# A change to a kernel

A Trainium2 kernel in raw Bass for eight cores. Each change is traced through the code before it is run; then its result is given, and at the end why.

## The inputs

From the reference program:

~~~python
D_MODEL = 1024
BATCH = 1
SEQ = 512
DEPTH = 1
MEM_LEN = 256
EPS = 1e-6
ROPE_THETA = 10000.0
HG_HEADS = 4
HG_DK = 128
HG_DV = 128
HG_WIDTH = HG_HEADS * HG_DK
HG_CHUNK = 64
DSA_HEADS = 8
DSA_Q_LORA = 256
DSA_KV_LORA = 128
DSA_NOPE = 64
DSA_ROPE = 32
DSA_VDIM = 64
DSA_WIDTH = DSA_HEADS * DSA_VDIM
IDX_HEADS = 8
IDX_DIM = 64
TOPK_MAX = 256
Q_BLOCK = 128
MEM_HEADS = 4
MEM_DH = 128
MEM_WIDTH = MEM_HEADS * MEM_DH
D_FF = 4 * D_MODEL
N_BRANCH = 3
IN_SPLITS = (HG_WIDTH, HG_WIDTH, HG_WIDTH, HG_WIDTH,
             DSA_Q_LORA, DSA_KV_LORA, DSA_ROPE, IDX_DIM, IDX_HEADS,
             MEM_WIDTH,
             N_BRANCH * D_MODEL)
IN_WIDTH = sum(IN_SPLITS)
kernel_name = 'hybrid_hgrn2_dsa_memxattn_block'
_drawn_inputs = setup_inputs
def setup_inputs(seed: int = 0) -> dict:
    key = jax.random.key(seed)
    ks = jax.random.split(key, 32)
    f32 = jnp.float32
    def nrm(k, shape, fan_in):
        return jax.random.normal(k, shape, f32) * fan_in ** -0.5
    def gain(k, shape):
        return 1.0 + 0.05 * jax.random.normal(k, shape, f32)
    L = DEPTH
    return {
        'x': jax.random.normal(ks[0], (BATCH, SEQ, D_MODEL), f32),
        'mem': jax.random.normal(ks[1], (BATCH, MEM_LEN, D_MODEL), f32),
        'attn_norm_w': gain(ks[2], (L, D_MODEL)),
        'w_in': nrm(ks[3], (L, D_MODEL, IN_WIDTH), D_MODEL),
        'hgrn_lower_bounds': 0.5 * jax.random.normal(ks[4], (L + 1, HG_WIDTH), f32),
        'hgrn_out_norm_w': gain(ks[5], (L, HG_WIDTH)),
        'dsa_q_norm_w': gain(ks[6], (L, DSA_Q_LORA)),
        'dsa_kv_norm_w': gain(ks[7], (L, DSA_KV_LORA)),
        'dsa_kidx_norm_w': gain(ks[8], (L, IDX_DIM)),
        'dsa_w_uq': nrm(ks[9], (L, DSA_Q_LORA, DSA_HEADS, DSA_NOPE), DSA_Q_LORA),
        'dsa_w_qr': nrm(ks[10], (L, DSA_Q_LORA, DSA_HEADS, DSA_ROPE), DSA_Q_LORA),
        'dsa_w_uk': nrm(ks[11], (L, DSA_HEADS, DSA_NOPE, DSA_KV_LORA), DSA_NOPE),
        'dsa_w_uv': nrm(ks[12], (L, DSA_HEADS, DSA_KV_LORA, DSA_VDIM), DSA_KV_LORA),
        'dsa_w_qidx': nrm(ks[13], (L, DSA_Q_LORA, IDX_HEADS, IDX_DIM), DSA_Q_LORA),
        'mem_norm_w': gain(ks[14], (L, D_MODEL)),
        'w_mem_kv': nrm(ks[15], (L, D_MODEL, 2 * MEM_WIDTH), D_MODEL),
        'w_br_hgrn': nrm(ks[16], (L, HG_WIDTH, D_MODEL), HG_WIDTH),
        'w_br_dsa': nrm(ks[17], (L, DSA_WIDTH, D_MODEL), DSA_WIDTH),
        'w_br_mem': nrm(ks[18], (L, MEM_WIDTH, D_MODEL), MEM_WIDTH),
        'w_out': nrm(ks[19], (L, D_MODEL, D_MODEL), D_MODEL),
        'mlp_norm_w': gain(ks[20], (L, D_MODEL)),
        'w_mlp_up': nrm(ks[21], (L, D_MODEL, D_FF), D_MODEL),
        'w_mlp_down': nrm(ks[22], (L, D_FF, D_MODEL), D_FF),
        'final_norm_w': gain(ks[23], (D_MODEL,)),
    }
def setup_inputs(seed=0):
    import zlib
    import numpy as np
    out = dict(_drawn_inputs(seed))
    spreads = {}
    factors = {'hgrn_out_norm_w': 15.557,
     'dsa_q_norm_w': 3.111,
     'dsa_kv_norm_w': 5.195,
     'dsa_kidx_norm_w': 3.577,
     'mem_norm_w': 8.0,
     'mlp_norm_w': 3.957}
    for name, (base, spread) in spreads.items():
        noise = np.random.default_rng([zlib.crc32(name.encode()), seed]).standard_normal(out[name].shape)
        drawn = base * np.exp(spread * noise) if base else spread * noise
        out[name] = __import__('jax').numpy.asarray(drawn.astype(out[name].dtype))
    for name, factor in factors.items():
        out[name] = (out[name] * factor).astype(out[name].dtype)
    return out
~~~

## The kernel

This version passes the check below. Parts that the changes do not touch are left out, as marked.

~~~python
from contextlib import ExitStack
import numpy as np
from concourse import mybir
CORES = 8
P = 128
D = 1024
T = 512
M = 256
Q = T // CORES
KT, TT, MT = D // P, T // P, M // P
EPS = 1e-6
H = 4
HP = H // 2
LEVELS = [32, 16, 8, 4, 2, 1]
NL = len(LEVELS)
DH = 8
JH = DH // 2
NOPE, ROPE, VD, LAT, QL, IDX = 64, 32, 64, 128, 256, 64
# ... lines 19 to 27 left out
NEG = -1.0e30
TAKEN = -3.0e38
GROUPS = 4
# ... lines 31 to 37 stand in the diff
             ("sm", 1, 0), ("rs",), ("sm", 1, 1), ("gate", 2, 2), ("hf", 1, 0), ("gate", 2, 3), ("cqT",), ("hf", 1, 1),
             ("ckvT",), ("proj",), ("kiT",), ("krT",), ("gate", 0, 0), ("gate", 0, 1), ("mms",), ("qiT",), ("qrT",),
# ... lines 40 to 53 left out
UNITS_OF = {"sm": 1, "hf": 1, "proj": 2, "km": 1, "vm": 1, "mq": 2, "hqg": 1, "hv": 1, "gate": 1, "br": 2,
# ... lines 55 to 61 left out
ROWS_OF_HALVES = (0, 1, 4, 5, 2, 3, 6, 7)
SIDES = ("left", "right")
BY_HALVES = (("br", 1), ("out",))
WITHIN = {("br", 2): [("ob",), ("br", 2)], ("br", 1): [("br", 1, "left"), ("mgT", "left"), ("br", 1, "right")],
# ... lines 66 to 72 stand in the diff
SAME_BANK = {("rs",): ("ms",)}
def banks_of(step):
    name, at = step[0], step[1:]
    if name in SPREAD_OVER_TWO:
        return [(name, t) for t in range(SPREAD_OVER_TWO[name])] if not any(at) else []
    if step in WITHIN:
        return WITHIN[step]
    if step in BY_HALVES:
# ... lines 81 to 97 left out
        return max(i for i, step in enumerate(PE_ORDER) if step[0] == name)
    if name in ("pv", "down"):
        return max(i for i, step in enumerate(PE_ORDER) if step[0] == name)
# ... lines 101 to 107 left out
    for at, step in enumerate(PE_ORDER):
        for n, key in enumerate(banks_of(step)):
# ... lines 110 to 117 left out
    name, at = step[0], step[1:]
# ... lines 119 to 129 left out
def unit_table():
    units, first, counted = [], {}, 0
    for step in PE_ORDER:
        if step[0] in IN_SIDES and step[2] == 1:
# ... lines 134 to 138 left out
        first[step] = len(units)
# ... lines 140 to 155 left out
def split_table(units):
    halves, counted = [], 0
    for n, (step, _, signal) in enumerate(units):
        if step[0] in ("hf", "km"):
            halves += [(n, 0, ("full", banks_of(step)[0])), (n, 1, signal)]
        elif step[0] in SPLIT:
# ... lines 162 to 168 stand in the diff
    UNITS, FIRST = unit_table()
    HALVES = split_table(UNITS)
    top = [-(-nc.sbuf_base // 32) * 32]
    def region(size):
        at = top[0]
        top[0] += -(-size // 32) * 32
        return at
    def place(name, shape, at=None, dt=f32):
        size = int(np.prod(shape[1:])) * 4
        return nc.alloc_sbuf_tensor_at(name, shape, dt, offset=region(size) if at is None else at)
    RING_AT = [region(UNIT * 4) for _ in range(SLOTS)]
    HI_AT = region(UNIT * 4)
    w_hi = [place(f"w_hi{n}", [P, UNIT // 2], HI_AT + n * UNIT * 2, r32) for n in range(2)]
    w_hi01 = place("w_hi01", [P, UNIT], HI_AT, r32)
# ... lines 183 to 189 stand in the diff
    col = place("col", [P, N_COLS])
    stat = place("stat", [P, 192])
    XH_AT, XL_AT = region(16384), region(16384)
# ... lines 193 to 198 stand in the diff
    k = place("k", [P, H, T], XS_AT + 8192)
    kdT = place("kdT", [P, TT, H * P], XS_AT + 8192)
    prob = place("prob", [P, JH, T], XS_AT)
# ... lines 202 to 232 left out
    QX_AT = region(6656)
# ... lines 234 to 236 left out
    qn = place("qn", [P, JH * NOPE], QX_AT + 5632)
    uk = place("uk", [P, DH // 2 * LAT], QX_AT)
# ... lines 239 to 250 stand in the diff
    mP = place("mP", [P, HP, M], RELU_AT + 2048)
    olatT = place("olatT", [P, JH * P], RELU_AT)
    final_row = place("final_row", [Q + 1, N], RELU_AT + 2048)
# ... lines 254 to 259 stand in the diff
    GLA_AT, HG_AT = region(8192), region(5120)
    sq = place("sq", [P, 4, T], GLA_AT)
# ... lines 262 to 276 left out
    h1 = place("h1", [P, N], HG_AT)
# ... lines 278 to 303 left out
    slot_of, before = [], []
    for n, (step, _, signal) in enumerate(UNITS):
# ... lines 306 to 315 left out
    ident, fold = cst[:, 0:P], cst[:, P:2 * P]
    st = [0]
    def stats(n):
        st[0] += n
        return stat[:, st[0] - n:st[0]]
# ... lines 321 to 330 left out
    w_raw, w_idx = stats(DH), stats(JH)
    m_max, m_nb, m_sum, m_inv = stats(HP), stats(HP), stats(HP), stats(HP)
# ... lines 333 to 339 stand in the diff
    def half(h, per):
        return slice(Q * (h // per), Q * (h // per) + Q)
    ctx = ExitStack()
    with ctx:
        bank = [ctx.enter_context(nc.psum_tensor(f"bank{n}", [P, N], f32)) for n in range(BANKS)]
        def sem(name):
            return ctx.enter_context(nc.semaphore(name))
        bank_full = [sem(f"bank_full{n}") for n in range(BANKS)]
        bank_taken = [sem(f"bank_taken{n}") for n in range(BANKS)]
        slot_in = [sem(f"slot_in{s}") for s in range(len(slots))]
        unit_used, half_used, first_hi_made, first_lo_made, hi_made, sm_lo_made, split_done = (
            sem("unit_used"), sem("half_used"), sem("first_hi_made"), sem("first_lo_made"), sem("hi_made"),
            sem("sm_lo_made"), sem("split_done"))
# ... lines 353 to 361 stand in the diff
        m_squared, m_added, m_summed, m_rstd, mn_lo_made = (
            sem("m_squared"), sem("m_added"), sem("m_summed"), sem("m_rstd"), sem("mn_lo_made"))
        lb_diff, lb_exp, lb_ready = sem("lb_diff"), sem("lb_exp"), sem("lb_ready")
        s_squared, s_mean, s_rstd = sem("s_squared"), sem("s_mean"), sem("s_rstd")
        lat_normed, keys_roped, cq_normed = sem("lat_normed"), sem("keys_roped"), sem("cq_normed")
        q_roped, relu_used = sem("q_roped"), sem("relu_used")
        f_ready, log_f_ready, summed, decayed, kd_ready = (
            sem("f_ready"), sem("log_f_ready"), sem("summed"), sem("decayed"), sem("kd_ready"))
        lev_diff, lev_exp, lev_ready, A_ready, qd_ready = (
            sem("lev_diff"), sem("lev_exp"), sem("lev_ready"), sem("A_ready"), sem("qd_ready"))
# ... lines 372 to 382 stand in the diff
        def taken(e, key):
# ... lines 384 to 393 left out
        def half_parts(n):
            at, side, _ = HALVES[n]
            width = WIDTH_OF.get(UNITS[at][0][0], UNIT) // 2
            cs = slice(side * width, (side + 1) * width)
# ... lines 398 to 400 left out
        def first_parts(k0, k1):
            cs = slice(k0 * 2 * P, k1 * 2 * P)
            return slots[slot_of[0]][:, cs], w_hi01[:, cs], w_lo[slot_of[0]][:, cs]
        def bank_of(key):
            return bank[TURN[key][0]]
        def take(instruction, key):
            instruction.then_inc(bank_taken[TURN[key][0]], 1)
        block = ctx.enter_context(nc.Block())
        @block.sync
        def _(sp):
            def block_of(n, c0, c1):
                return slots[slot_of[n]][:, c0:c1], stream[n][c0 * P:c1 * P].rearrange("(p c) -> p c", p=P)
            def load(n):
# ... lines 414 to 417 left out
                if n == len(UNITS) - 1:
                    sp.dma_start(*block_of(n, 0, at)).then_inc(last_half_in, 16)
                sp.dma_start(*block_of(n, at, width)).then_inc(slot_in[slot_of[n]], 16)
            sp.dma_start(col[:], cols).then_inc(first_in, 16)
            for c, (kind, k0, k1) in enumerate(FRONT):
                if kind == "x":
                    sp.dma_start(xr[:, k0:k1, :], x[k0 * P * T:k1 * P * T].rearrange("(p k t) -> p k t", p=P, t=T)).then_inc(
                        front_in[c], 16)
                else:
                    sp.dma_start(*block_of(0, k0 * 2 * P, k1 * 2 * P)).then_inc(front_in[c], 16)
            for n in range(1, len(UNITS)):
# ... lines 429 to 453 stand in the diff
                load(n)
            sp.wait_ge(res_ready, 2)
            sp.dma_start(out, res[:]).then_inc(stored, 16)
            sp.wait_ge(stored, 16)
        @block.gpsimd
        def _(pool):
# ... lines 460 to 465 left out
            def split(count):
                for n in range(halves_split[0], halves_split[0] + count):
                    whole, hi, lo = half_parts(n)
                    pool.wait_ge(hi_made, n - 1)
                    pool.tensor_tensor(lo, whole, hi.bitcast(f32), ALU.subtract).then_inc(split_done, 1)
                halves_split[0] += count
            def rsqrt(rs, ms):
                return pool.tensor_tensor(rs, ms, minus_half[:, 0:rs.shape[-1]], ALU.pow)
            def gates_of_forgetting(h):
                pool.wait_ge(forget_made, h + 1)
                pool.tensor_scalar(b[:, h, :], k[:, h, :], c1[:, h:h + 1], c0[:, h:h + 1], ALU.mult,
                                   ALU.add).then_inc(f_ready, 1)
# ... lines 478 to 483 stand in the diff
            pool.tensor_tensor(xq[:], x_hi[:, :, 0:Q].bitcast(f32), x_lo[:, :, 0:Q].bitcast(f32), ALU.add).then_inc(xq_made, 1)
            split(1)
            taken(pool, ("ms",))
            rsqrt(x_rs, x_ms).then_inc(x_rstd, 1)
# ... lines 488 to 492 left out
            rsqrt(s_rs, s_ms).then_inc(s_rstd, 1)
# ... lines 494 to 497 left out
            rsqrt(m_rs, m_ms).then_inc(m_rstd, 1)
            split(1)
            pool.wait_ge(decayed, 1)
            for h in range(H):
                link(pool.memset(b[:, h, 0:Q], 0.0))
                pool.tensor_tensor(b[:, h, Q:T], b[:, h, Q:T], k[:, h, Q:T], ALU.mult).then_inc(kd_ready, 1)
            split(8)
# ... lines 505 to 515 stand in the diff
                n, _, before_, _ = TURN[key]
# ... lines 517 to 544 left out
            def packed(step, key, lhs, width, at=0, ks=2, units=None, first=0, total=None, ready=(), ahead={}):
                units = UNITS_OF[step[0]] if units is None else units
                total = units * ks if total is None else total
                for n in range(units):
# ... lines 549 to 553 left out
                    for kk in range(ks):
                        kx = first + n * ks + kk
                        for side in range(2):
                            ws = (kk * 2 + side) * width
# ... lines 558 to 567 stand in the diff
                        if not right and n in ready:
                            taken(pe, ready[n])
                        w = weights(step, n)
                        for kk in range(2):
# ... lines 572 to 578 stand in the diff
                        filled(last, key)
# ... lines 580 to 590 left out
            def merged_half(n):
                pe.wait_ge(merged_ready, n + 1)
                transposes(("mgT", SIDES[n]), blocks(merged, 4)[2 * n:2 * n + 2])
            def h1_half(n):
                taken(pe, ("out", SIDES[n]))
                transposes(("hT", SIDES[n]), blocks(h1, 4)[2 * n:2 * n + 2])
            def sparse_out():
                taken(pe, ("pv",))
                pe.wait_ge(uv_in, 16)
# ... lines 600 to 611 left out
            for step in PE_ORDER:
                name, at = step[0], step[1:]
                if name in SPREAD_OVER_TWO:
# ... lines 615 to 618 left out
                    for kk in range(per):
                        kx = (at[0] * 2 + at[1]) * per + kk
                        for t, key in enumerate(keys):
# ... lines 622 to 625 left out
                            last = three(bank_of(key)[:, c:width], hi[:, kx, t * P:(t + 1) * P], lo[:, kx, t * P:(t + 1) * P],
                                         h_part[:, ws], l_part[:, ws], kx == 0, kx == KT - 1)
                            if kx == KT - 1 and t < len(keys) - 1:
# ... lines 629 to 635 stand in the diff
                    sums_of_squares(step, m_summed, 1, msum, MT)
# ... lines 637 to 657 left out
                elif name in ("hf", "km"):
                    if step == ("km", 0, 0):
                        pe.wait_ge(mn_lo_made, KT)
# ... lines 661 to 703 left out
                elif name == "sc":
# ... lines 705 to 708 left out
                    rs_, cs = slice(at[0] % 2 * IDX, (at[0] % 2 + 1) * IDX), slice(at[0] // 2 * P, (at[0] // 2 + 1) * P)
# ... lines 710 to 810 left out
                elif name == "br":
                    if at[0] == 1:
                        taken(pe, ("ob",))
                        lhs = lambda kk: obT[:, kk, :]
                    else:
                        taken(pe, ("oaT",) if at[0] == 0 else ("ocT",))
                        src = oaT if at[0] == 0 else ocT
                        lhs = lambda kk, src=src: src[:, own(kk)]
# ... lines 819 to 836 left out
                elif name == "pv":
# ... lines 838 to 841 left out
                    for t in range(TT):
                        last = pe.matmul(bank_of(("pv",))[:, j * P:(j + 1) * P], lat[:, t, 0:LAT],
                                         probT[:, j, t * P:(t + 1) * P], start=t == 0, stop=t == TT - 1)
# ... lines 845 to 852 stand in the diff
                    free(step)
                    packed(step, step, lambda kk: of_rows(hT, kk), N, ready={2: ("hT", "right")},
                           ahead={} if at[0] else {1: lambda: h1_half(1)})
                elif name == "hss":
                    pe.wait_ge(fold_made, 2)
                    pe.wait_ge(h_squared, 1)
                    free(step)
                    filled(pe.matmul(bank_of(step)[:, 0:1], fold, h_ss, start=True, stop=True), step)
                elif name == "yss":
                    free(step)
                    for right in range(2):
                        pe.wait_ge(y_squared, right + 1)
                        last = pe.matmul(bank_of(step)[:, 0:1], fold, y_ss[:, right:right + 1], start=not right, stop=right == 1)
                    filled(last, step)
                elif name == "fin":
                    pe.wait_ge(one_set, 1)
                    pe.wait_ge(final_in, 16)
# ... lines 870 to 878 left out
                elif name == "down":
# ... lines 880 to 885 left out
                    for n in range(UNITS_OF["down"]):
                        if step == LAST:
                            right, k0 = n // 2, n % 2 * 4
# ... lines 889 to 910 left out
        def _(act):
# ... lines 912 to 919 left out
            def split(n):
# ... lines 921 to 932 left out
                act.activation(hi, whole, ACT.Copy).then_inc(hi_made, 1)
# ... lines 934 to 937 left out
            act.wait_ge(first_in, 16)
            for c, (kind, k0, k1) in enumerate(FRONT):
                act.wait_ge(front_in[c], 16)
                if kind == "w":
                    whole, hi, _ = first_parts(k0, k1)
                    act.activation(hi, whole, ACT.Copy).then_inc(first_hi_made, 1)
                else:
                    for kk in range(k0, k1):
                        act.activation(x_hi[:, kk, :], xr[:, kk, :], ACT.Copy,
                                       scale=col[:, V_ATTN + kk:V_ATTN + kk + 1]).then_inc(x_hi_made, 1)
            for kk in range(KT):
                if kk % 4 == 0:
                    split(2 + kk // 4)
# ... lines 951 to 956 stand in the diff
            split(7)
# ... lines 958 to 989 left out
            act.wait_ge(mem_in, 16)
# ... lines 991 to 1001 left out
            copy(ckvT[:], ("ckvT",), scale=col[:, V_KV:V_KV + 1])
# ... lines 1003 to 1008 stand in the diff
            split(8)
# ... lines 1010 to 1024 left out
            act.activation(eb[:], bo[:], ACT.Exp).then_inc(decayed, 1)
            copy(m_rb[:], ("mrs",), bank_of(("mrs",))[:, 0:M])
# ... lines 1027 to 1034 stand in the diff
            link(act.activation(tg[:], bank_of(("hqg",))[:, HP * P:2 * HP * P], ACT.Tanh, scale=x_rh))
            link(act.activation(hg[:], bank_of(("hqg",))[:, HP * P:2 * HP * P], ACT.Copy, scale=x_rq))
# ... lines 1037 to 1042 left out
            for kk in range(KT):
                act.activation(mn_hi[:, kk, :], memr[:, kk, :], ACT.Copy,
                               scale=col[:, V_MEM + kk:V_MEM + kk + 1]).then_inc(mn_hi_made, 1)
            copy(S[:], ("S",))
            taken(act, ("hv", 0))
            act.activation(v_odd[Q:P, :].rearrange("p (i c) -> p i c", c=P),
# ... lines 1049 to 1056 stand in the diff
            split(15)
            for j in range(HP):
# ... lines 1059 to 1090 left out
            for n, side in enumerate(SIDES):
                cs = slice(n * N // 2, (n + 1) * N // 2)
# ... lines 1093 to 1108 left out
            for right, side in enumerate(SIDES):
                cs = slice(right * N // 2, (right + 1) * N // 2)
                taken(act, ("down", side))
                act.activation(gated[:, cs], h1[:, cs], ACT.Square, scale=D ** -0.5,
                               accum_out=y_ss[:, right:right + 1]).then_inc(y_squared, 1)
            act.wait_ge(y_rstd, 1)
            act.wait_ge(weighed, 1)
            act.activation(res[:, N // 2:N], res[:, N // 2:N], ACT.Copy, scale=y_rs).then_inc(res_ready, 1)
        @block.vector
        def _(dve):
# ... lines 1119 to 1125 left out
            dve.wait_ge(first_in, 16)
            a0, a1 = col[:, V_LB:V_LB + H], col[:, V_LB + H:V_LB + 2 * H]
# ... lines 1128 to 1133 stand in the diff
                    dve.wait_ge(x_summed, kk - 1)
                dve.tensor_tensor(xsum[:], sq[:, 0, :] if kk == 1 else xsum[:], sq[:, kk % 4, :],
                                  ALU.add).then_inc(x_summed, 1)
            pieces = 0
            for kind, k0, k1 in FRONT:
                if kind == "w":
# ... lines 1140 to 1142 left out
                    dve.tensor_tensor(lo, whole, hi.bitcast(f32), ALU.subtract).then_inc(first_lo_made, 1)
                else:
                    for kk in range(k0, k1):
                        dve.wait_ge(x_hi_made, kk + 1)
                        dve.scalar_tensor_tensor(x_lo[:, kk, :], xr[:, kk, :], col[:, V_ATTN + kk:V_ATTN + kk + 1],
                                                 x_hi[:, kk, :].bitcast(f32), ALU.mult, ALU.subtract).then_inc(x_lo_made, 1)
            dve.wait_ge(hi_made, 1)
            whole, hi, lo = half_parts(2)
            dve.tensor_tensor(lo, whole, hi.bitcast(f32), ALU.subtract).then_inc(sm_lo_made, 1)
# ... lines 1152 to 1163 left out
            take(dve.tensor_scalar(x_ms, bank_of(("ms",))[:, 0:TT], 1.0 / D, EPS, ALU.mult, ALU.add), ("ms",))
# ... lines 1165 to 1203 left out
            rotate(kr4[:], lat[:, :, LAT + IDX:NLAT], rk[:, :, IDX:IDX + ROPE // 2],
                   rk[:, :, IDX + ROPE // 2:QK], parts(tmp1, TT, ROPE), parts(tmp2, TT, ROPE), JH).then_inc(keys_roped, 1)
            def add_mem(n):
# ... lines 1207 to 1209 left out
                dve.tensor_tensor(work[:], relu[:, 0, :] if n == 1 else work[:], relu[:, n % 2, :],
                                  ALU.add).then_inc(m_added, 1)
            add_mem(1)
            scale_forget(2)
            scale_forget(3)
            add_mem(2)
# ... lines 1216 to 1222 stand in the diff
                cos = rq[:, c:c + width // 2].unsqueeze(1).to_broadcast([P, JH, width // 2])
                sin = rq[:, c + width // 2:c + width].unsqueeze(1).to_broadcast([P, JH, width // 2])
# ... lines 1225 to 1237 left out
            dve.tensor_copy(b_last, b[:, :, T - 1]).then_inc(summed, 1)
            for j in range(JH):
# ... lines 1240 to 1242 left out
                else:
                    dve.scalar_tensor_tensor(work[:], relu[:, j % 2, :], w_idx[:, j:j + 1], work[:], ALU.mult,
                                             ALU.add).then_inc(relu_used, 1)
# ... lines 1246 to 1252 stand in the diff
                link(dve.max(m8, work[:]))
                link(dve.match_replace(work[:], m8, work[:], TAKEN))
            full(dve, ("kdT", TT - 1))
            for n, m in enumerate(LEVELS):
                pairs = bo[:].rearrange("p (n m) -> p n m", m=2 * m)
                ref = pairs[:, :, m - 1:m].to_broadcast([P, H * Q // (2 * m), 2 * m])
# ... lines 1259 to 1266 stand in the diff
                                         mn_hi[:, kk, :].bitcast(f32), ALU.mult, ALU.subtract).then_inc(mn_lo_made, 1)
            dve.wait_ge(lev_exp, 1)
# ... lines 1269 to 1273 left out
            dve.wait_ge(decayed, 1)
# ... lines 1275 to 1281 stand in the diff
                taken(dve, ("lev", p))
                dve.tensor_reduce(A[:, p, :], Am[:, p, :].rearrange("p (n t) -> p t n", t=Q), axis=AX.X,
                                  op=ALU.add).then_inc(A_ready, 1)
# ... lines 1285 to 1288 left out
            dve.tensor_scalar(o_ms, o_ms, EPS, None, ALU.add).then_inc(o_mean, 1)
# ... lines 1290 to 1340 left out
            for n, side in enumerate(SIDES):
                key, cs = ("br", 1, side), slice(n * N // 2, (n + 1) * N // 2)
# ... lines 1343 to 1346 left out
                dve.tensor_tensor(merged[:, cs], merged[:, cs], gated[:, cs], ALU.add).then_inc(merged_ready, 1)
# ... lines 1348 to 1355 stand in the diff
                take(dve.tensor_tensor(hT[:, cs].rearrange("p (c t) -> p c t", t=Q),
                                       bank_of(key)[:, 0:N // 2].rearrange("p (c t) -> p c t", t=Q), weight, ALU.mult), key)
# ... lines 1358 to 1362 left out
            for right, side in enumerate(SIDES):
                key, cs = ("down", side), slice(right * N // 2, (right + 1) * N // 2)
# ... lines 1365 to 1367 left out
                last = dve.tensor_tensor(res[:, cs], h1[:, cs], bank_of(("fin",))[:, cs], ALU.mult)
# ... lines 1369 to 1388 stand in the diff
            inv = (np.float32(10000.0) ** (-np.arange(0, d, 2, dtype=np.float32) / np.float32(d))).astype(np.float32)
            ang = pos.astype(np.float32)[:, None] * inv[None, :]
            cos, sin = np.cos(ang), np.sin(ang)
# ... lines 1392 to 1398 stand in the diff
    small, mq = w_in[:, sm:sm + QL + LAT + ROPE + IDX + DH], sm + QL + LAT + ROPE + IDX + DH
# ... lines 1400 to 1422 left out
    for step in PE_ORDER:
# ... lines 1424 to 1450 left out
        elif step == LAST:
            turned = down[n * D:(n + 1) * D].reshape(KT, P, D)[list(ROWS_OF_HALVES)].reshape(2, 4, P, 2, 2, N // 2)
# ... lines 1453 to 1456 left out
    units = [w for step in PE_ORDER if step in made for w in made[step]]
    stream = np.zeros((len(units), P * UNIT), np.float32)
    table, _ = unit_table()
# ... lines 1460 to 1466 left out
def lay_out(inputs):
    a = {n: np.asarray(v) for n, v in inputs.items()}
    uk = a["dsa_w_uk"][0].reshape(DH // 2, P, LAT).transpose(1, 0, 2).reshape(P, DH // 2 * LAT)
    cols = np.concatenate([a["attn_norm_w"].reshape(KT, P), a["mem_norm_w"].reshape(KT, P),
                           a["mlp_norm_w"].reshape(2, KT // 2, P).transpose(1, 0, 2).reshape(KT, P),
                           a["hgrn_lower_bounds"].reshape(2 * H, P), a["dsa_q_norm_w"].reshape(QL // P, P),
                           a["dsa_kv_norm_w"].reshape(1, P),
# ... lines 1474 to 1501 stand in the diff
    out = nc.dram_tensor("out", (P, N), mybir.dt.float32, kind="ExternalOutput").ap()
    hybrid_block(nc, *args, out)
# ... lines 1504 to 1506 left out
~~~

## The check

Each version is built for the chip and then run in the instruction-level simulator with its race detector on. The run must end, and the outputs must be finite and agree with the reference within bounds. A version can fail by a data race, a semaphore race, a deadlock, NaN or inf, wrong values, a read of memory that it has not written, or a refusal by the build. The simulator fills memory that was never written with NaN and refuses most reads of bytes that still belong to an earlier tile.

## Change 1, to the kernel above

~~~diff
--- before.py
+++ after.py
@@ -31,7 +31,10 @@
 N = 512
 V_ATTN, V_MEM, V_MLP, V_LB = 0, KT, 2 * KT, 3 * KT
 V_Q, V_KV, V_HG = V_LB + 2 * H, V_LB + 2 * H + QL // P, V_LB + 2 * H + QL // P + 1
-N_COLS = V_HG + H
+V_ROW, V_OWN = V_HG + H, V_HG + H + 1
+V_FROM = V_OWN + 1
+V_LEVELS = V_FROM + 1
+N_COLS = V_LEVELS + 2 * NL
 N_PROJ = 2 * JH * (QK + NOPE)
 UNIT = 2048
 PE_ORDER = ([("hf", 0, 0), ("hf", 0, 1), ("sm", 0, 0), ("sm", 0, 1), ("gate", 2, 0), ("gate", 2, 1), ("ms",),
@@ -66,7 +69,7 @@
           ("out",): [("mgT", "right"), ("out", "left"), ("hT", "left"), ("out", "right")],
           ("up", 0): [("hT", "right"), ("up", 0)]}
 LAST = ("down", GROUPS - 1)
-SLOTS = 9
+SLOTS = 10
 BANKS = 8
 PARTS = 4
 IN_PARTS = ("gate", "hqg")
@@ -162,7 +165,7 @@
             counted += 1
             halves += [(n, 0, ("half", counted)), (n, 1, signal)]
     return halves
-def hybrid_block(nc, x, xown, mem, stream, w_uk, wuv, const, rope_k, rope_q, levmask, mask, cols, rows, final_rows, out):
+def hybrid_block(nc, x, mem, stream, w_uk, wuv, rope_k, cols, rows, final_rows, out):
     f32, r32 = mybir.dt.float32, mybir.dt.float32r
     ALU, ACT, AX = mybir.AluOpType, mybir.ActivationFunctionType, mybir.AxisListType
     TURN = bank_turns()
@@ -183,7 +186,6 @@
     cst = place("cst", [P, 2 * P])
     RK_AT = region(JH * P * 4)
     rk = place("rk", [P, TT, QK], RK_AT)
-    lmask = place("lmask", [P, (NL + 1) * Q], RK_AT)
     qaT = place("qaT", [P, JH, P], RK_AT)
     rq = place("rq", [P, QK])
     row = place("row", [P, IDX])
@@ -193,6 +195,9 @@
     x_hi = place("x_hi", [P, KT, T], XH_AT, r32)
     x_lo = place("x_lo", [P, KT, T], XL_AT, r32)
     xq = place("xq", [P, KT, Q])
+    x_own = place("x_own", [P, KT, Q])
+    causal = place("causal", [P, T])
+    lmask = place("lmask", [P, (NL + 1) * Q])
     XS_AT = region(16384)
     xr = place("xr", [P, KT, T], XS_AT)
     b = place("b", [P, H, T], XS_AT)
@@ -239,12 +244,10 @@
     v_odd = place("v_odd", [P, H // 2 * P], QX_AT + 2048)
     u = place("u", [P, 2, N], QX_AT)
     uv = place("uv", [P, DH * VD], QX_AT + 4096)
-    XO_AT = region(N * 4)
-    xo = place("xo", [P, N], XO_AT)
-    xsum = place("xsum", [P, T], XO_AT)
-    causal = place("causal", [P, T], XO_AT)
+    xsum = place("xsum", [P, T])
     RELU_AT = region(4096)
     relu = place("relu", [P, 2, T], RELU_AT)
+    steps = place("steps", [P, 2 * NL, Q], RELU_AT)
     w_hi += [place("w_hi4", [P, UNIT // 2], RELU_AT, r32)]
     Am = place("Am", [P, H // 2, (NL + 1) * Q], RELU_AT)
     mPT = place("mPT", [P, HP * M], RELU_AT)
@@ -254,6 +257,7 @@
     WORK_AT, BIAS_AT = region(2048), region(2048)
     work = place("work", [P, T], WORK_AT)
     res = place("res", [P, N], WORK_AT)
+    count_up = place("count_up", [P, T], WORK_AT)
     x_rb = place("x_rb", [P, T], BIAS_AT)
     bias = place("bias", [P, T], BIAS_AT)
     obT = place("obT", [P, JH, Q], BIAS_AT)
@@ -333,7 +337,7 @@
     m8 = stats(8)
     d_max, d_sum, d_inv = stats(JH), stats(JH), stats(JH)
     h_ss, h_ms, h_r2 = stats(1), stats(1), stats(1)
-    y_ss, y_ms, y_rs = stats(2), stats(1), stats(1)
+    y_ss, y_rs = stats(2), stats(1)
     def own(h):
         at = (h % HP) * P + (h // HP) * Q
         return slice(at, at + Q)
@@ -353,9 +357,11 @@
         x_hi_made, xq_made, mn_hi_made, own_scales_made, forget_made = (
             sem("x_hi_made"), sem("xq_made"), sem("mn_hi_made"), sem("own_scales_made"), sem("forget_made"))
         front_in = [sem(f"front_in{c}") for c in range(len(FRONT))]
-        first_half_in, last_half_in, mem_in, ident_in, first_in, rows_in, rq_in, masks_in, uk_in, uv_in, xo_in, final_in = (
-            sem("first_half_in"), sem("last_half_in"), sem("mem_in"), sem("ident_in"), sem("first_in"), sem("rows_in"), sem("rq_in"),
-            sem("masks_in"), sem("uk_in"), sem("uv_in"), sem("xo_in"), sem("final_in"))
+        first_half_in, last_half_in, mem_in, first_in, rows_in, uk_in, uv_in, final_in = (
+            sem("first_half_in"), sem("last_half_in"), sem("mem_in"), sem("first_in"), sem("rows_in"), sem("uk_in"), sem("uv_in"),
+            sem("final_in"))
+        counted_up, ident_made, steps_made, masks_made, x_own_made, rq_made = (
+            sem("counted_up"), sem("ident_made"), sem("steps_made"), sem("masks_made"), sem("x_own_made"), sem("rq_made"))
         dve_step, act_step, pool_step = sem("dve_step"), sem("act_step"), sem("pool_step")
         one_set, x_lo_made, x_squared, x_summed, x_rstd = (
             sem("one_set"), sem("x_lo_made"), sem("x_squared"), sem("x_summed"), sem("x_rstd"))
@@ -372,11 +378,9 @@
         o_squared, o_mean, o_rstd, oa_ready = sem("o_squared"), sem("o_mean"), sem("o_rstd"), sem("oa_ready")
         m_maxed, m_exped = sem("m_maxed"), sem("m_exped")
         d_maxed, d_exped, d_normed = sem("d_maxed"), sem("d_exped"), sem("d_normed")
-        merged_ready, h_squared, fold_made, causal_made, lmask_in, lmask_made, v_odd_made, bias_made = (
-            sem("merged_ready"), sem("h_squared"), sem("fold_made"), sem("causal_made"), sem("lmask_in"), sem("lmask_made"),
-            sem("v_odd_made"), sem("bias_made"))
-        weighed, y_squared, y_mean, y_rstd, res_ready, stored = (
-            sem("weighed"), sem("y_squared"), sem("y_mean"), sem("y_rstd"), sem("res_ready"), sem("stored"))
+        merged_ready, h_squared, fold_made, v_odd_made = sem("merged_ready"), sem("h_squared"), sem("fold_made"), sem("v_odd_made")
+        weighed, y_squared, y_rstd, res_ready, stored = (
+            sem("weighed"), sem("y_squared"), sem("y_rstd"), sem("res_ready"), sem("stored"))
         def full(e, key):
             n, fills, _, _ = TURN[key]
             e.wait_ge(bank_full[n], fills)
@@ -429,25 +433,15 @@
                 step, at, _ = UNITS[n]
                 if step == ("sm", 0, 0):
                     sp.dma_start(*block_of(n, 0, 2 * SM)).then_inc(first_half_in, 16)
-                if step == ("sm", 1, 0):
-                    sp.dma_start(ident, const).then_inc(ident_in, 16)
                 if at == 0 and step == ("proj",):
                     sp.dma_start(row[:], rows).then_inc(rows_in, 16)
                     sp.dma_start(rk[:], rope_k.rearrange("p (t c) -> p t c", t=TT)).then_inc(rows_in, 16)
                 if step == ("gate", 0, 0):
                     sp.dma_start(memr[:], mem.rearrange("p (k m) -> p k m", k=KT)).then_inc(mem_in, 16)
-                    sp.dma_start(rq[:], rope_q).then_inc(rq_in, 16)
-                if step == ("hv", 0, 0):
-                    full(sp, ("ms",))
-                    sp.dma_start(causal[0:Q, :], mask).then_inc(masks_in, 16)
                 if step == ("km", 0, 0):
                     full(sp, ("qnT",))
                     sp.dma_start(uk[:], w_uk).then_inc(uk_in, 16)
                     sp.dma_start(uv[:], wuv).then_inc(uv_in, 16)
-                    sp.dma_start(lmask[0:Q, :], levmask).then_inc(lmask_in, 16)
-                if at == 0 and step == ("out",):
-                    sp.wait_ge(bias_made, 1)
-                    sp.dma_start(xo[:], xown).then_inc(xo_in, 16)
                 if at == 0 and step == ("down", 0):
                     full(sp, ("mP",))
                     sp.dma_start(final_row[0:Q + 1:Q, :], final_rows).then_inc(final_in, 16)
@@ -478,6 +472,8 @@
                 pool.wait_ge(f_ready, h + 1)
                 link(pool.tensor_scalar(ko[:, own(h)], k[:, h, 0:Q], c3[:, h:h + 1], c2[:, h:h + 1], ALU.mult, ALU.add))
                 link(pool.tensor_scalar(k[:, h, Q:T], k[:, h, Q:T], c3[:, h:h + 1], c2[:, h:h + 1], ALU.mult, ALU.add))
+            pool.iota(count_up[:], [[1, T]], base=0, channel_multiplier=0, allow_small_or_imprecise_dtypes=True).then_inc(
+                counted_up, 1)
             link(pool.memset(minus_half, -0.5))
             split(1)
             pool.wait_ge(x_lo_made, KT)
@@ -505,11 +501,9 @@
             pool.wait_ge(o_mean, 1)
             rsqrt(o_rs, o_ms).then_inc(o_rstd, 1)
             split(2)
-            pool.wait_ge(ident_in, 16)
+            pool.wait_ge(ident_made, 1)
             for n in range(2):
                 pool.tensor_tensor(fold[:, n * Q:(n + 1) * Q], ident[:, 0:Q], ident[:, Q:P], ALU.add).then_inc(fold_made, 1)
-            pool.wait_ge(y_mean, 1)
-            rsqrt(y_rs, y_ms).then_inc(y_rstd, 1)
         @block.tensor
         def _(pe):
             def free(key):
@@ -558,10 +552,18 @@
                             last = pe.matmul(bank_of(key)[side * Q:(side + 1) * Q, at:at + width], lhs(n * ks + kk),
                                              w[:, ws:ws + width], start=kx == 0, stop=kx == total - 1)
                     done_with(last, step, n)
-            def packed_by_halves(step, lhs, ready=(), ahead={}):
+            def own_tokens(key, right):
+                for kk in range(right * HP, KT, 4):
+                    for n in range(HP):
+                        side, c = kk // 4, n * P
+                        pe.matmul(bank_of(key)[side * Q:(side + 1) * Q, c:c + P], x_own[:, kk + n, :], ident, start=n == 0,
+                                  stop=False)
+            def packed_by_halves(step, lhs, ready=(), ahead={}, first=None):
                 units, hw = UNITS_OF[step[0]], N // 2
                 for right, key in enumerate(step + (side,) for side in SIDES):
                     free(key)
+                    if first:
+                        first(key, right)
                     for n in range(units):
                         if (right, n) in ahead:
                             ahead[right, n]()
@@ -572,7 +574,7 @@
                             for side in range(2):
                                 ws = (kk * 2 + side) * N + right * hw
                                 last = pe.matmul(bank_of(key)[side * Q:(side + 1) * Q, 0:hw], lhs(2 * n + kk), w[:, ws:ws + hw],
-                                                 start=n == 0 and kk == 0, stop=n == units - 1 and kk == 1)
+                                                 start=not first and n == 0 and kk == 0, stop=n == units - 1 and kk == 1)
                         if right:
                             done_with(last, step, n)
                     if not right:
@@ -629,7 +631,7 @@
                                 filled(last, key)
                     tell(last, signal)
                 elif name == "rs":
-                    pe.wait_ge(ident_in, 16)
+                    pe.wait_ge(ident_made, 1)
                     pe.wait_ge(x_rstd, 1)
                     transposes(step, [x_rs[:, t:t + 1].to_broadcast([P, P]) for t in range(TT)])
                 elif name == "mms":
@@ -845,8 +847,9 @@
                     if j == JH - 1:
                         filled(last, ("pv",))
                 elif name == "out":
+                    pe.wait_ge(x_own_made, 1)
                     packed_by_halves(step, lambda kk: of_rows(mgT, kk), {0: ("mgT", "left"), 2: ("mgT", "right")},
-                                     {(0, 1): lambda: merged_half(1), (1, 2): lambda: h1_half(0)})
+                                     {(0, 1): lambda: merged_half(1), (1, 2): lambda: h1_half(0)}, own_tokens)
                 elif name == "up":
                     if at[0] == 0:
                         taken(pe, ("hT", "left"))
@@ -951,6 +954,7 @@
                 if kk >= 4:
                     act.wait_ge(x_summed, max(kk - 4, 1))
                 act.activation(sq[:, kk % 4, :], xr[:, kk, :], ACT.Square).then_inc(x_squared, 1)
+            act.activation(x_own[:], xr[:, :, 0:Q], ACT.Copy).then_inc(x_own_made, 1)
             split(4)
             split(5)
             split(6)
@@ -1003,6 +1007,9 @@
             forget_tanh(3)
             square_mem(2)
             square_mem(3)
+            act.wait_ge(rows_in, 32)
+            for side in range(2):
+                act.activation(rq[side * Q:(side + 1) * Q, :], rk[0:Q, 0, :], ACT.Copy).then_inc(rq_made, 1)
             copy(qn[:], ("qn",), bank_of(("qn",))[:, 0:JH * NOPE])
             act.wait_ge(f_ready, H)
             act.activation(b[:], b[:], ACT.Ln).then_inc(log_f_ready, 1)
@@ -1027,8 +1034,6 @@
             split(10)
             split(11)
             gate_tanh(0)
-            act.wait_ge(masks_in, 16)
-            act.activation(causal[Q:P, :], causal[0:Q, :], ACT.Copy).then_inc(causal_made, 1)
             for t in range(TT):
                 copy(kdT[:, t, :], ("kdT", t))
             full(act, ("hqg",))
@@ -1049,8 +1054,6 @@
                            v[0:Q, 0, :].rearrange("p (i s c) -> p i s c", s=2, c=P)[:, :, 1, :], ACT.Copy).then_inc(v_odd_made, 1)
             act.wait_ge(lev_diff, 1)
             act.activation(lev[:], lev[:], ACT.Exp).then_inc(lev_exp, 1)
-            act.wait_ge(lmask_in, 16)
-            act.activation(lmask[Q:P, :], lmask[0:Q, :], ACT.Copy).then_inc(lmask_made, 1)
             copy(mq[:], ("mq",), bank_of(("mq",))[:, 0:HP * P], scale=x_rq)
             split(14)
             gate_tanh(1)
@@ -1128,6 +1131,19 @@
             link(dve.tensor_tensor(lbx[:, 0:H], a0, a1, ALU.max))
             link(dve.tensor_tensor(lbx[:, H:2 * H], a0, lbx[:, 0:H], ALU.subtract))
             dve.tensor_tensor(lbx[:, 2 * H:3 * H], a1, lbx[:, 0:H], ALU.subtract).then_inc(lb_diff, 1)
+            dve.wait_ge(counted_up, 1)
+            column = lambda at: col[:, at:at + 1]
+            own_count = count_up[:, 0:Q]
+            dve.tensor_scalar(ident, count_up[:, 0:P], column(V_ROW), None, ALU.is_equal).then_inc(ident_made, 1)
+            dve.tensor_tensor(steps[:], own_count.unsqueeze(1).to_broadcast([P, 2 * NL, Q]),
+                              col[:, V_LEVELS:V_LEVELS + 2 * NL].unsqueeze(2).to_broadcast([P, 2 * NL, Q]),
+                              ALU.is_ge).then_inc(steps_made, 1)
+            dve.tensor_scalar(lmask[:, NL * Q:(NL + 1) * Q], own_count, column(V_OWN), None, ALU.is_equal).then_inc(masks_made, 1)
+            dve.tensor_scalar(causal[:, 0:Q], own_count, column(V_OWN), NEG, ALU.is_gt, ALU.mult).then_inc(masks_made, 1)
+            dve.tensor_scalar(causal[:, Q:T], count_up[:, Q:T], column(V_FROM), NEG, ALU.is_lt, ALU.mult).then_inc(masks_made, 1)
+            dve.wait_ge(steps_made, 1)
+            dve.tensor_tensor(lmask[:, 0:NL * Q].rearrange("p (n t) -> p n t", t=Q), steps[:, 0:NL, :], steps[:, NL:2 * NL, :],
+                              ALU.subtract).then_inc(masks_made, 1)
             def add_squares(kk):
                 dve.wait_ge(x_squared, kk + 1)
                 if kk > 1:
@@ -1216,7 +1232,7 @@
             add_mem(3)
             dve.wait_ge(m_added, 3)
             dve.tensor_tensor(msum[:], work[:, 0:M], work[:, M:2 * M], ALU.add).then_inc(m_summed, 1)
-            dve.wait_ge(rq_in, 16)
+            dve.wait_ge(rq_made, 2)
             full(dve, ("qir",))
             src = parts(bank_of(("qir",)), JH, QK)
             for dst, at, width, c in ((qi, 0, IDX, 0), (qr, IDX, ROPE, IDX)):
@@ -1246,7 +1262,7 @@
                 dve.wait_ge(relu_used, j + 1)
             link(dve.tensor_copy(bias[0:Q, :], work[Q:P, :]))
             link(dve.tensor_tensor(work[0:Q, :], work[0:Q, :], bias[0:Q, :], ALU.add))
-            dve.wait_ge(masks_in, 16)
+            dve.wait_ge(masks_made, 4)
             link(dve.tensor_tensor(work[0:Q, :], work[0:Q, :], causal[0:Q, :], ALU.add))
             link(dve.tensor_copy(work[Q:P, :], work[0:Q, :]))
             for _ in range(ROUNDS):
@@ -1259,8 +1275,7 @@
                 link(dve.tensor_tensor(lev[:, n, :].rearrange("p (n m) -> p n m", m=2 * m), pairs, ref, ALU.subtract))
             dve.scalar_tensor_tensor(lev[:], lev[:], -1.0, lev[:], ALU.mult, ALU.min).then_inc(lev_diff, 1)
             link(dve.tensor_scalar(bias[:], work[:], TAKEN, NEG, ALU.not_equal, ALU.mult))
-            dve.wait_ge(causal_made, 1)
-            dve.tensor_tensor(bias[:], bias[:], causal[:], ALU.min).then_inc(bias_made, 1)
+            dve.tensor_tensor(bias[:], bias[:], causal[:], ALU.min)
             for kk in range(KT):
                 dve.wait_ge(mn_hi_made, kk + 1)
                 dve.scalar_tensor_tensor(mn_lo[:, kk, :], memr[:, kk, :], col[:, V_MEM + kk:V_MEM + kk + 1],
@@ -1275,7 +1290,6 @@
             dve.tensor_tensor(qd[:], qT[:], eb[:], ALU.mult).then_inc(qd_ready, 1)
             taken(dve, ("hqg",))
             link(dve.scalar_tensor_tensor(silu[:], tg[:], 1.0, hg[:], ALU.add, ALU.mult))
-            dve.wait_ge(lmask_made, 1)
             for p in range(H // 2):
                 full(dve, ("lev", p))
                 take(dve.tensor_tensor(Am[:, p, :], bank_of(("lev", p))[:, 0:(NL + 1) * Q], lmask[:], ALU.mult), ("lev", p))
@@ -1348,8 +1362,7 @@
             for n, side in enumerate(SIDES):
                 key, cs = ("out", side), slice(n * N // 2, (n + 1) * N // 2)
                 full(dve, key)
-                dve.wait_ge(xo_in, 16)
-                take(dve.tensor_tensor(h1[:, cs], xo[:, cs], bank_of(key)[:, 0:N // 2], ALU.add), key)
+                take(dve.tensor_copy(h1[:, cs], bank_of(key)[:, 0:N // 2]), key)
                 key = ("hT", side)
                 weight = col[:, V_MLP + n * HP * 2:V_MLP + (n + 1) * HP * 2].unsqueeze(2).to_broadcast([P, 2 * HP, Q])
                 full(dve, key)
@@ -1369,20 +1382,15 @@
                 if not right:
                     link(last)
             last.then_inc(weighed, 1)
-            full(dve, ("yss",))
-            dve.tensor_scalar(y_ms, bank_of(("yss",))[:, 0:1], EPS, None, ALU.add).then_inc(y_mean, 1)
             dve.wait_ge(y_rstd, 1)
             dve.tensor_scalar(res[:, 0:N // 2], res[:, 0:N // 2], y_rs, None, ALU.mult).then_inc(res_ready, 1)
 def shape_constants(core):
-    s, t = np.arange(P)[:, None], np.arange(P)[None, :]
-    const = (s == t).astype(np.float32)
-    s, t = s[:Q], t[:, :Q]
-    levmask = np.concatenate([(s // (2 * m) == t // (2 * m)) & (s % (2 * m) < m) & (t % (2 * m) >= m) for m in LEVELS]
-                             + [s == t], axis=1).astype(np.float32)
+    s = np.arange(P) % Q
+    starts = [np.where(s % (2 * m) < m, s // (2 * m) * (2 * m) + m, 2 * Q) for m in LEVELS]
+    columns = [np.arange(P), s, np.full(P, T - core * Q)] + starts + [at + m for at, m in zip(starts, LEVELS)]
+    columns = np.stack(columns, axis=1).astype(np.float32)
     own = core * Q + np.arange(Q)
     place = np.concatenate([own, own[0] - (T - Q) + np.arange(T - Q)])
-    seen = (place[None, :] >= 0) & (place[None, :] <= own[:, None])
-    mask = np.where(seen, 0.0, NEG).astype(np.float32)
     def table(pos):
         out = []
         for d in (IDX, ROPE):
@@ -1392,7 +1400,7 @@
             out += [cos, sin]
         return np.concatenate(out, axis=1).astype(np.float32)
     rope_k = table(np.maximum(place, 0)).reshape(TT, P, QK).transpose(1, 0, 2).reshape(P, TT * QK)
-    return const, levmask, mask, rope_k, table(np.concatenate([own, own]))
+    return columns, rope_k
 def weight_units(a):
     w_in, w_kv = a["w_in"][0], a["w_mem_kv"][0]
     hq, hf, hv, hg, sm = (n * H * P for n in range(5))
@@ -1474,28 +1482,25 @@
                            a["hgrn_out_norm_w"].reshape(HP, HP, P).transpose(1, 0, 2).reshape(H, P)]).T
     rows = np.repeat(a["dsa_kidx_norm_w"], P, axis=0)
     shared = {"mem": a["mem"][0].T.reshape(KT, P, M).transpose(1, 0, 2).reshape(P, KT * M), "stream": weight_units(a), "uk": uk,
-              "wuv": a["dsa_w_uv"][0].transpose(1, 0, 2).reshape(LAT, DH * VD), "cols": cols, "rows": rows,
+              "wuv": a["dsa_w_uv"][0].transpose(1, 0, 2).reshape(LAT, DH * VD), "rows": rows,
               "final_rows": a["final_norm_w"].reshape(2, N)}
     tokens = a["x"][0]
     maps = []
     for core in range(CORES):
-        const, levmask, mask, rope_k, rope_q = shape_constants(core)
+        columns, rope_k = shape_constants(core)
         own = tokens[core * Q:(core + 1) * Q]
         x = np.zeros((T, D), np.float32)
         x[0:Q] = own
         x[T - core * Q:T] = tokens[0:core * Q]
         turned = x.T.reshape(KT, P, T).transpose(1, 0, 2).reshape(P, KT * T)
         turned = in_blocks(turned, [(k0 * T, k1 * T) for kind, k0, k1 in FRONT if kind == "x"])
-        packed = np.concatenate([own[:, 0:N], own[:, N:D]], axis=0)
-        maps.append(shared | {"x": turned, "xown": packed, "const": const,
-                              "rope_k": rope_k, "rope_q": rope_q, "levmask": levmask, "mask": mask})
+        maps.append(shared | {"x": turned, "rope_k": rope_k, "cols": np.concatenate([cols, columns], axis=1)})
     return maps
-ARGS = ["x", "xown", "mem", "stream", "uk", "wuv", "const", "rope_k", "rope_q", "levmask", "mask", "cols", "rows",
-        "final_rows"]
+ARGS = ["x", "mem", "stream", "uk", "wuv", "rope_k", "cols", "rows", "final_rows"]
 def kernel(**inputs):
     import concourse.bacc as bacc
     from concourse.bass_utils import run_bass_kernel_spmd
-    nc = bacc.Bacc("TRN2", target_bir_lowering=False, num_devices=CORES)
+    nc = bacc.Bacc("TRN2", target_bir_lowering=False, num_devices=CORES, dynamic_dma_scratch_size=1024)
     maps = [{f"in_{n}": np.ascontiguousarray(m[n]) for n in ARGS} for m in lay_out(inputs)]
     args = [nc.dram_tensor(n, value.shape, mybir.dt.from_np(value.dtype), kind="ExternalInput").ap()
             for n, value in maps[0].items()]
~~~

### Trace

1. Diff inventory, in order.
- `N_COLS` grows by 15: `V_ROW`, `V_OWN`, `V_FROM`, 2*NL level columns.
- `SLOTS` goes from 9 to 10.
- The signature drops `xown, const, rope_q, levmask, mask`.
- `lmask` leaves `RK_AT`; `x_own`, `causal`, `lmask` get their own regions; `xo` goes; `xsum` stands alone.
- `steps` aliases `RELU_AT`; `count_up` aliases `WORK_AT`.
- `y_ms` leaves the stats.
- Semaphores: input DMA ones go; `counted_up`, `ident_made`, `steps_made`, `masks_made`, `x_own_made`, `rq_made` come; `bias_made`, `causal_made`, `lmask_in`, `lmask_made`, `y_mean` go.
- SP loses five DMAs and their waits.
- Pool gains `iota`, waits `ident_made`, and loses the y rsqrt.
- PE gains `own_tokens`; `rs` waits `ident_made`; `out` waits `x_own_made`.
- ACT gains the `x_own` copy and two `rq` copies, and loses the causal and lmask copies.
- DVE builds the masks, waits `rq_made` 2 and `masks_made` 4, copies `h1` from PSUM, and loses the `y_ms` instruction.
- The host makes 15 columns per core; the scratch becomes 1024 bytes.

2. Do the columns match? `columns` is arange(P), s, T - core*Q, then 6 starts, then 6 starts plus m: 3 + 12 = 15. `N_COLS` = V_HG + 4 + 3 + 12. The old `cols` has 8+8+8+8+2+1+4 = 39 = V_HG + H, so `V_ROW` = 39 is the first new column. They match.

3. Are the mask values right? For m=32, s=5: start 32, end 64, so `steps` difference is 1 on t in [32, 64), as the old levmask. For s=40: 40 % 64 >= 32, start 128, end 160, both zero over t < 64. For m=1, s=62: start 63, end 64, giving only t=63. The diagonal block is t == s. `causal` on columns below 64 is NEG where t > s. On t >= 64 the old `place` is core*64 - 448 + t - 64, nonnegative from t = 512 - 64*core, which is `V_FROM`. Core 0 masks all of 64..511, core 7 none. The values agree; unmasked entries can be -0.0, harmless to add and min.

4. Ordering of the mask build. DVE waits `counted_up` 1, incremented by the `iota` itself. It waits `first_in` 16 before reading `col`. `steps_made` 1 is waited before the subtraction. `masks_made` gets 1 (diagonal) + 2 (causal) + 1 (levels) = 4, and `dve.wait_ge(masks_made, 4)` precedes both the causal add and the later `Am` multiply. Every mask consumer on DVE is therefore behind a completion wait.

5. Overlays. `steps` takes 12*64*4 = 3072 of 4096 bytes; `count_up` takes 2048 of 2048. `w_hi4` shares `steps`' bytes. Can an ACT split write it while DVE reads `steps`? The rotation of `w_hi` is in unprinted lines. `split(4)` comes after ACT's `x_summed` wait, and DVE makes `x_summed` after the subtraction in its FIFO. The printed lines leave only the earlier splits 2 and 3 uncertain, and nothing shows them in buffer 4.

6. `x_own`. ACT has waited every `front_in` before copying `xr[:, :, 0:Q]`. The first printed writer of `b` on Pool waits `forget_made`, and ACT's `forget_tanh(3)` comes later than the copy. PE waits `x_own_made` 1 before `out`. For right=0, kk = 0, 4; for right=1, kk = 2, 6. Side = kk//4, and n = 0, 1 puts features (kk+n)*128 at columns 0 and 128. That equals the former packing of own[:, 0:512] over own[:, 512:1024], cut in halves.

7. Accumulation bits in `own_tokens`. Per the Trainium skill on PSUM, `first_mm` clears the bank over the quadrants written. Side 0 writes rows 0..63 and side 1 rows 64..127, so each side's n=0 start clears only its own quadrants. n=1 finds clear bits and overwrites; the weights use `start=not first and ...`, False, and add. The last carries `stop`. `ident` was awaited at `rs`, earlier in PE_ORDER. The residual is present exactly once, so `tensor_copy` into `h1` is consistent.

8. `rq`. ACT waits `rows_in` 32 (row and rk DMAs), then makes two copies of `rk[0:Q, 0, :]`; places 0..63 are the own positions. DVE waits 2. Increments total 2. The values equal the old table of own twice.

9. Space. Added: slot 8192, `x_own` 2048, `causal` 2048, `lmask` 1792, `col` at most 64; `XO_AT` 2048 becomes `xsum` 2048. Sum is about 14144. The default scratch of 16384 falls to 1024, releasing 15360. Growth is below the release; the full total cannot be formed.

10. Removed waits. `bias_made` guarded only the `xo` DMA in the printed lines, and `full(sp, ("ms",))` guarded the causal DMA. Both DMAs are gone. The readers of the finished `bias` are left out.

11. The y norm. Removed from DVE: `full(dve, ("yss",))` and `dve.tensor_scalar(y_ms, ...).then_inc(y_mean, 1)`. Removed from Pool: `pool.wait_ge(y_mean, 1)` and `rsqrt(y_rs, y_ms).then_inc(y_rstd, 1)`. What now writes `y_rs` and raises `y_rstd`? The declaration keeps `y_rstd`, and the added lines of every hunk contain no increment of it. PE's `yss` fills the bank, but no printed reader follows.

12. The waiters remain: ACT `act.wait_ge(y_rstd, 1)` before scaling the right half, and DVE `dve.wait_ge(y_rstd, 1)` before the left half. The count stays 0, since the only printed incrementer was the deleted Pool line. `res_ready` then stays 0, and SP's `sp.wait_ge(res_ready, 2)` never passes. Could an unprinted line raise it? Unprinted lines are unchanged, and in the earlier version the Pool rsqrt was the producer; a second raiser would have let readers take `y_rs` too soon.

13. Weighing. The missing producer stops ACT, DVE and SP at the tail on every schedule. The possible `steps`/`w_hi4` overlap and the unprinted `bias` readers are only uncertainties. The forecast is a deadlock at `y_rstd`.

Verdict before the run: it deadlocks (chance of passing: 3 in 100).

### Result

The version deadlocked.

~~~text
DeadlockException: Deadlock detected!
simulate(): machine quiescent with 6 timeline(s) still parked — deadlock:
  Core 0: ACT is stuck at I-2042 (EventSemaphore, just before kernel.py:1119): y_rstd (Sem222) is 0 and must be >= 1. Nothing found on this core adds to it.
  Core 0: DVE is stuck at I-2467 (TensorScalarPtr, kernel.py:1386): y_rstd (Sem222) is 0 and must be >= 1. Nothing found on this core adds to it.
  Core 0: SP is stuck at I-347 (DMACopy, kernel.py:450): res_ready (Sem223) is 0 and must be >= 2. ACT I-2043 (Activation, kernel.py:1119) would add 1, but comes 1 instruction after I-2042, where ACT is stuck; 1 more instruction would add to it.
  Core 0: PE is stuck at I-2476 (EventSemaphore, just after kernel.py:868): barrier_Pool_Activation_PE_DVE_SP_release (Sem97) is 0 and must be >= 1. PL I-2483 (EventSemaphore) would add 4, but comes 1 instruction after I-2482, where PL is stuck.
  Core 0: PL is stuck at I-2482 (EventSemaphore, just after kernel.py:506): barrier_Pool_Activation_PE_DVE_SP_gather (Sem96) is 1 and must be >= 4. ACT I-2473 (Drain, just after kernel.py:1119) would add 1, but comes 3 instructions after I-2042, where ACT is stuck; 2 more instructions would add to it.
~~~

## Trying a fix

Steps 11 and 12 found it: ACT I-2042 and DVE I-2467 need `y_rstd` at 1, which nothing raises. SP waits for `res_ready` 2 behind them. A repair must give `y_rs` a producer; the DVE-to-Pool hand-over is restored, without `y_ms`, because its engine operations already ran.

~~~diff
--- before.py
+++ after.py
@@ -380,6 +380,6 @@
         d_maxed, d_exped, d_normed = sem("d_maxed"), sem("d_exped"), sem("d_normed")
         merged_ready, h_squared, fold_made, v_odd_made = sem("merged_ready"), sem("h_squared"), sem("fold_made"), sem("v_odd_made")
-        weighed, y_squared, y_rstd, res_ready, stored = (
-            sem("weighed"), sem("y_squared"), sem("y_rstd"), sem("res_ready"), sem("stored"))
+        weighed, y_squared, y_mean, y_rstd, res_ready, stored = (
+            sem("weighed"), sem("y_squared"), sem("y_mean"), sem("y_rstd"), sem("res_ready"), sem("stored"))
         def full(e, key):
             n, fills, _, _ = TURN[key]
@@ -505,4 +505,6 @@
             for n in range(2):
                 pool.tensor_tensor(fold[:, n * Q:(n + 1) * Q], ident[:, 0:Q], ident[:, Q:P], ALU.add).then_inc(fold_made, 1)
+            pool.wait_ge(y_mean, 1)
+            rsqrt(y_rs, y_rs).then_inc(y_rstd, 1)
         @block.tensor
         def _(pe):
@@ -1383,4 +1385,6 @@
                     link(last)
             last.then_inc(weighed, 1)
+            full(dve, ("yss",))
+            dve.tensor_scalar(y_rs, bank_of(("yss",))[:, 0:1], EPS, None, ALU.add).then_inc(y_mean, 1)
             dve.wait_ge(y_rstd, 1)
             dve.tensor_scalar(res[:, 0:N // 2], res[:, 0:N // 2], y_rs, None, ALU.mult).then_inc(res_ready, 1)
~~~

DVE waits for the `yss` bank, writes the mean plus `EPS` into `y_rs` and raises `y_mean`; Pool takes the power in place and raises `y_rstd` to 1. Both waiters then pass, `res_ready` reaches 2 and SP stores. Only one semaphore is added and no SBUF. The in-place power reads and writes one column on the same lanes. Wrong values or a race in left-out lines could still have been hidden. Chance of passing: 87 in 100.

The patched version passed the check.

The run confirms that both waiters pass and the outputs agree; it was not run on a chip. The patch cures the fault: `y_rs` is computed before it scales `res`, and the in-place power needs no `y_ms`. It gives up the change's removal of `y_mean` and of the hand-over between DVE and Pool. The three hunks work only together, so none was tested alone.

## Why change 1 failed

The deciding rule is that a `wait_ge` passes only when increments reach its value. It comes from the code and the message. Before the change, DVE's `y_mean` released the Pool rsqrt, whose own increment released both readers of `y_rs`. A chip would hang too, since no instruction supplies the count; the Trainium skill's page on debugging hangs lists unsatisfiable semaphore waits as a cause. Not run on a chip.

The trace in hindsight. Steps 11 and 12 decided it, and the run of the patched version bears them out.

Step 9 holds: 8192 + 2048 + 2048 + 1792 + 64 = 14144, which is 1216 bytes below the 15360 released. It left the full total open; the failing version built and ran, which settles that it fits.

Step 5 left the early splits' buffers open, on unprinted lines. Step 6 rested on `forget_tanh(3)`, while Pool's first write of `b` needs only the first count of `forget_made`, whose place is not printed. Step 10 left the `bias` readers open. The patched version keeps all three arrangements and passed the check with the race detector on, so none fails that check; for the chip this settles nothing.

To carry over. When a change deletes instructions that raise a semaphore, list every remaining `wait_ge` on that semaphore and find the kept or added instructions whose increments reach the awaited value. A declaration that stays, as that of `y_rstd` did, raises nothing.
